# A change to a kernel

A Trainium2 kernel in raw Bass. Each change is traced through the code before it is run; then its result is given, and at the end why.

## The inputs

From the reference program:

~~~python
D_MODEL = 2048
BATCH = 1
SEQ = 256
DEPTH = 2
GRID_W = 64
CTX_LEN = 256
Q_BLOCK = 128
ROPE_THETA = 10000.0
EPS = 1e-6
ALPHA = (2 * DEPTH) ** 0.25
BETA = (8 * DEPTH) ** -0.25
N_EVEN = (DEPTH + 1) // 2
N_ODD = DEPTH // 2
CONV_WIDTH = D_MODEL // 2
CONV_SIZE = 3
MLA_HEADS = D_MODEL // 256
MLA_Q_RANK = 512
MLA_KV_RANK = 512
MLA_NOPE = 128
MLA_ROPE = 64
MLA_V = 128
MIX_EVEN = CONV_WIDTH + MLA_HEADS * MLA_V
EVEN_IN = 3 * CONV_WIDTH + MLA_Q_RANK + MLA_KV_RANK + MLA_ROPE + MIX_EVEN
GQA_HEAD_DIM = 128
GQA_HEADS = D_MODEL // GQA_HEAD_DIM
GQA_KV_HEADS = GQA_HEADS // 4
GQA_GROUP = GQA_HEADS // GQA_KV_HEADS
MIX_ODD = GQA_HEADS * GQA_HEAD_DIM
ODD_IN = MIX_ODD + 2 * GQA_KV_HEADS * GQA_HEAD_DIM + MIX_ODD
D_MIX = D_MODEL
GLA_W = D_MIX // 4
GDN_W = D_MIX // 4
DIFF_W = D_MIX // 2
GLA_HEADS = 4
GLA_DV = GLA_W // GLA_HEADS
GLA_DK = GLA_DV // 2
GLA_RANK = 16
GLA_TAU = 16.0
GDN_HEADS = 4
GDN_D = GDN_W // GDN_HEADS
CONV_K = 4
DIFF_HEADS = 4
CHUNK = 64
def setup_inputs(seed=0):
    out = dict(first_inputs(seed))
    for name, value in second_inputs(seed + 1).items():
        if name != "x":
            out[name + "_2"] = value
    return out
def setup_inputs(seed=0):
    import zlib
    import numpy as np
    out = dict(_drawn_inputs(seed))
    spreads = {}
    factors = {'ctx': 8.0,
     'c_ctx': 3.923,
     'b_mod': 8.0,
     'a_q_norm': 8.0,
     'a_w_qb': 8.0,
     'a_kv_norm': 8.0,
     'a_w_kvb': 3.843,
     'c_q_norm': 8.0,
     'c_k_norm': 8.0,
     'norm_w_2': 3.267,
     'b_ada_2': 3.562,
     'gla_b_lr_2': 8.0,
     'gla_norm_w_2': 8.0,
     'gdn_norm_w_2': 6.489,
     'diff_q_norm_w_2': 8.0,
     'diff_k_norm_w_2': 8.0,
     'diff_norm_w_2': 7.708}
    for name, (base, spread) in spreads.items():
        noise = np.random.default_rng([zlib.crc32(name.encode()), seed]).standard_normal(out[name].shape)
        drawn = base * np.exp(spread * noise) if base else spread * noise
        out[name] = __import__('jax').numpy.asarray(drawn.astype(out[name].dtype))
    for name, factor in factors.items():
        out[name] = (out[name] * factor).astype(out[name].dtype)
    return out
~~~

## The kernel

This version passes the check below. Parts that the changes do not touch are left out, as marked.

~~~python
from contextlib import ExitStack, contextmanager
import numpy as np
import concourse.bass as bass
from concourse import mybir
ALU = mybir.AluOpType
ACT = mybir.ActivationFunctionType
F32 = mybir.dt.float32
F32R = mybir.dt.float32r
I32 = mybir.dt.int32
U32 = mybir.dt.uint32
AX = mybir.AxisListType
P = 128
D = 2048
KT = D // P
SEQ = 256
CTX = 256
T = SEQ + CTX
DEPTH = 2
GRID_W = 64
EPS = 1e-6
ALPHA = (2 * DEPTH) ** 0.25
CONV_W = D // 2
CT = CONV_W // P
RANK = 512
RT = RANK // P
MLA_H = 8
ROPE_D = 64
MLA_DQ = P + ROPE_D
GQA_H = 16
GQA_KV = 4
GLA_H = 4
GLA_DK = 64
GLA_TAU = 16.0
GLR = 16
GDN_H = 4
DIFF_H = 4
CHUNK = 64
NCH = SEQ // CHUNK
LAM_INIT = [0.8 - 0.6 * float(np.exp(-0.3 * l)) for l in range(DEPTH)]
BW = 256
LEAD = 2
RAW, HALF = 4, 3
SHIFT_SCALE = 16
A_TILES = 49
X_PIECES, X_PIECE = 8, 1024
PHASES = [("ac_in", A_TILES), ("ax_in", A_TILES), ("ac_out", 16), ("ax_out", 16), ("cc_in", 8), ("cx_in", 40),
          ("c_out", 16), ("s_in2", 60), ("s_out2", 16), ("s_in3", 60), ("s_out3", 16)]
FIRST = {}
_b = 0
for _name, _n in PHASES:
    FIRST[_name] = (_b, _n)
    _b += _n
TILES = _b
class Tile:
    def __init__(self, q):
        self.q = q
        self.slot, self.up, self.bank = q % RAW, q % HALF, q % 2
        self.fill = 16 * (q // RAW + 1)
        self.split = self.done = q + 1
        self.uses = q // 2 + 1
        self.reuse = q - RAW + 1
def tile_of(phase, j):
    return Tile(FIRST[phase][0] + j)
VALUE_TILES = {"cc_in": range(4, 8), "cx_in": range(4, 8), "s_in2": [4, 5, 6, 7] + list(range(44, 52)),
               "s_in3": [4, 5, 6, 7] + list(range(44, 52))}
VALUE_NO = {}
for _name, _js in VALUE_TILES.items():
    for _j in _js:
        VALUE_NO[FIRST[_name][0] + _j] = len(VALUE_NO)
MOD_BLOCKS = [(0, j) for j in range(16, 24)] + [(1, j) for j in range(16)] + [(1, j) for j in range(16, 24)] + \
             [(2, j) for j in range(24)] + [(3, j) for j in range(24)]
GEMV_BLOCKS = 24
GEMV_UNITS = 8 * GEMV_BLOCKS
POOL_BLOCKS = MOD_BLOCKS[GEMV_BLOCKS:]
POOL_UNITS = 4 * len(POOL_BLOCKS)
# ... lines 76 to 84 stand in the diff
        tiles += [q] * (by(q) - len(tiles))
    assert len(tiles) == total
    return tiles
GEMV_TILE, POOL_TILE = unit_tiles(gemv_units_by, GEMV_UNITS), unit_tiles(pool_units_by, POOL_UNITS)
GEMV_AT, GEMV_COLS_AT, MOD_COLS_AT = {}, {}, {}
for _m in range(GEMV_UNITS):
    GEMV_AT.setdefault(max(GEMV_TILE[_m] - 2, 1), []).append(_m)
for _n in range(GEMV_BLOCKS):
    GEMV_COLS_AT[max(GEMV_TILE[8 * _n + 7] - 2, 1) + 1] = _n
for _p in range(len(POOL_BLOCKS)):
    _q = POOL_TILE[4 * _p + 3] - 1
    while _q in MOD_COLS_AT or _q in VALUE_NO or _q + 1 in GEMV_COLS_AT:
        _q += 1
    MOD_COLS_AT[_q] = _p
def own_bank(q):
    return any(FIRST[n][0] <= q < FIRST[n][0] + FIRST[n][1]
               for n in ("ac_out", "ax_out", "cc_in", "c_out", "s_out2", "s_out3"))
def columns_before(phase):
    return sum(q + 1 < FIRST[phase][0] for q in MOD_COLS_AT)
ROWS = {}
for _tile, _items in enumerate([
    [("b_mod", 96)],
    [("b_ada_2", 96), ("ln_g", 32)],
    [("ln_b", 32), ("norm_w_2", 32), ("a_q_norm", 4), ("a_kv_norm", 4), ("a_conv_w", 24),
     ("diff_lambda_2", 8), ("c_q_norm", 1), ("c_k_norm", 1), ("gla_norm_w_2", 2), ("gdn_norm_w_2", 2)],
    [("gdn_conv_w_2", 96), ("diff_q_norm_w_2", 2), ("diff_k_norm_w_2", 2), ("diff_norm_w_2", 4),
     ("gla_b_lr_2", 4)],
]):
    _at = _tile * P
    for _name, _n in _items:
        ROWS[_name] = (_at, _n)
        _at += _n
ROW_TILES = 4
def shape_constants():
    eye = np.eye(P, dtype=np.float32)
    def rotation(dim, group):
        r = np.zeros((P, P), np.float32)
        for g in range(0, dim, group):
            for i in range(group // 2):
                r[g + i, g + group // 2 + i] = -1.0
                r[g + group // 2 + i, g + i] = 1.0
        return r.T
    def tables(dim):
        rows, cols = np.arange(SEQ) // GRID_W, np.arange(SEQ) % GRID_W
        half = dim // 4
        inv = np.float32(10000.0) ** (-np.arange(half, dtype=np.float32) / np.float32(half))
        ang = np.zeros((P, SEQ), np.float32)
        for g, pos in enumerate((rows, cols)):
            a = pos.astype(np.float32)[None, :] * inv[:, None]
            ang[g * 2 * half:g * 2 * half + half] = a
            ang[g * 2 * half + half:(g + 1) * 2 * half] = a
        return np.cos(ang).astype(np.float32), np.sin(ang).astype(np.float32)
    s, c = np.arange(P)[:, None], np.arange(P)[None, :]
    same = (s // CHUNK) == (c // CHUNK)
    parts = {
        "ident": eye,
        "rot64": rotation(P, ROPE_D // 2),
        "rot128g": rotation(P, P // 2),
        "rot128": rotation(P, P),
        "incl": (same & (s <= c)).astype(np.float32),
        "causal": np.where(c <= s, 0.0, -1e30).astype(np.float32),
    }
    for lev in range(6):
        m = 1 << lev
        parts[f"level{lev}"] = ((s // (2 * m) == c // (2 * m)) & (s % (2 * m) < m) & (c % (2 * m) >= m)).astype(np.float32)
    parts["pick"] = np.zeros((P, 16), np.float32)
    parts["pick"][:, 7] = 1.0
    parts["keep"] = np.tile((np.arange(SEQ) % CHUNK != 0).astype(np.float32), (P, 1))
    parts["cos64"], parts["sin64"] = tables(ROPE_D)
    for table in (parts["cos64"], parts["sin64"]):
        table[ROPE_D:, 0:P] = table[0:ROPE_D, P:SEQ]
    parts["cos128"], parts["sin128"] = tables(P)
    parts["group_sum"] = (np.arange(P)[:, None] % 32 == np.arange(3)[None, :]).astype(np.float32)
    half = P // 2
    inv = np.float32(10000.0) ** (-np.arange(half, dtype=np.float32) / np.float32(half))
    parts["inv_freq"] = np.concatenate([inv, inv])[:, None].astype(np.float32)
    where, at = {}, 0
    for name, a in parts.items():
        where[name] = (at, a.shape[1])
        at += a.shape[1]
# ... lines 165 to 306 left out
def build(nc, io, out):
    with ExitStack() as ctx:
# ... lines 309 to 314 left out
        with ExitStack() as first:
            X, H, M, S, ring, E = [first.enter_context(nc.sbuf_tensor(name, shape, F32)) for name, shape in big]
# ... lines 317 to 325 left out
        mod = sb("mod", [P, 288])
# ... lines 327 to 534 left out
        X_STEPS = {"a_in": 0, "ac_out": 16, "ax_out": 20, "cc_in": 24, "cx_in": 28, "c_out": 32, "s_in2": 36,
                   "s_out2": 40, "s_in3": 44, "s_out3": 48}
# ... lines 537 to 540 left out
        def _(sp):
# ... lines 542 to 565 left out
            def load(tl, wv, col):
# ... lines 567 to 575 left out
                if tl.q == FIRST["ac_out"][0] + 4:
# ... lines 577 to 667 left out
        def _(act):
# ... lines 669 to 778 left out
            for s, phase in enumerate(("ac_in", "ax_in")):
                q0 = FIRST[phase][0]
# ... lines 781 to 848 left out
            for phase, chain in (("ac_out", Pace(turn_y())), ("ax_out", Pace(norm(0, XH, H_hi)))):
                for j in range(16):
                    upper(FIRST[phase][0] + j + LEAD)
# ... lines 852 to 857 left out
            def read_kv(phase, j):
                tl = tile_of(phase, j)
                first = SEQ if phase == "cc_in" else 0
                if j < 4:
                    result(tl, K1[:, j, first:first + SEQ])
                else:
                    result(tl, vtmp1[j % 2])
            def values_kv(phase, j):
                if j in VALUE_TILES[phase]:
                    t0 = 2 if phase == "cc_in" else 0
                    values(FIRST[phase][0] + j, V1[:, t0:t0 + 2, (j - 4) * P:(j - 3) * P])
            chain = Pace(norm(1, X256, M2))
            for j in range(8):
                if j:
                    read_kv("cc_in", j - 1)
                upper(FIRST["cc_in"][0] + j + LEAD)
# ... lines 874 to 934 left out
            for j in range(40):
                if j:
                    read_c(j - 1)
                upper(FIRST["cx_in"][0] + j + LEAD)
# ... lines 939 to 953 left out
            for j in range(16):
                upper(FIRST["c_out"][0] + j + LEAD)
# ... lines 956 to 991 left out
            for l in (2, 3):
# ... lines 993 to 1144 left out
                def values_s(j):
                    if 4 <= j < 8:
                        values(FIRST[ph][0] + j, GV[:, :, (j - 4) * P:(j - 3) * P])
                    elif 44 <= j < 52:
                        if j == 44:
                            after_p("y5_1", l)
                        values(FIRST[ph][0] + j, AV[:, :, (j - 44) * P:(j - 43) * P])
                chain = Pace(mixers())
                for j in range(60):
                    if j:
                        read_s(j - 1)
                    upper(FIRST[ph][0] + j + LEAD)
# ... lines 1157 to 1174 left out
                for j in range(16):
                    upper(FIRST[f"s_out{l}"][0] + j + LEAD)
# ... lines 1177 to 1188 left out
        def _(v):
# ... lines 1190 to 1349 left out
            for s, phase in enumerate(("ac_in", "ax_in")):
                q0 = FIRST[phase][0]
# ... lines 1352 to 1444 left out
            for phase, x, s, chain in (("ac_out", XH, 1, Pace(turn_y())), ("ax_out", X256, 0, Pace(norm(0, XH, H_hi)))):
                for j in range(16):
# ... lines 1447 to 1451 left out
                    lower(FIRST[phase][0] + j + LEAD)
                    mod_event(FIRST[phase][0] + j)
# ... lines 1454 to 1457 left out
            for j in range(8):
                chain.upto(2 * j)
                lower(FIRST["cc_in"][0] + j + LEAD)
                mod_event(FIRST["cc_in"][0] + j)
# ... lines 1462 to 1540 left out
            for j in range(40):
# ... lines 1542 to 1546 left out
                mod_event(FIRST["cx_in"][0] + j)
                chain.upto(2 * j)
                lower(FIRST["cx_in"][0] + j + LEAD)
# ... lines 1550 to 1555 left out
            def gains(l):
                nw, at = ROWS["norm_w_2"][0] + KT * (l - 2), MOD_AT[l]
                V(v.tensor_tensor(mod[:, at + KT:at + 2 * KT], mod[:, at + KT:at + 2 * KT], pcol[:, nw:nw + KT], ALU.mult))
# ... lines 1559 to 1574 left out
            for j in range(16):
                if j:
                    added("c_out", j - 1, X256, MOD_AT[1] + 2 * (2 * KT + j - 1))
                lower(FIRST["c_out"][0] + j + LEAD)
                mod_event(FIRST["c_out"][0] + j)
                if j == 4:
                    gains(2)
# ... lines 1582 to 1612 left out
            for l in (2, 3):
# ... lines 1614 to 1883 left out
                        diag = sc[:, :, tt * P:(tt + 1) * P]
                        V(v.tensor_tensor(diag, diag, cast(con("causal"), (P, 2, P)), ALU.add))
                        V(v.tensor_reduce(small[:, c:c + 2], sc[:, :, 0:n], AX.X, ALU.max))
                        rq = small[:, 32 + tt * 8 + 2 * (u // 2):34 + tt * 8 + 2 * (u // 2)]
                        step(VS, v.scalar_tensor_tensor(out=small[:, c + 2:c + 4], in0=small[:, c:c + 2], scalar=-1.0, in1=rq,
                                                    op0=ALU.mult, op1=ALU.mult), f"nm{u}", l)
                    def combine(u):
                        n, c = (u % 2 + 1) * P, 10 * (u % 2)
                        after_a(f"exp{u}", l)
                        V(v.reciprocal(small[:, c + 6:c + 8], small[:, c + 4:c + 6]))
                        V(v.tensor_scalar(small[:, c + 7:c + 8], small[:, c + 7:c + 8], small[:, 55:56], -1.0,
                                          ALU.mult, ALU.mult))
                        pp = df["P"][u % 2]
                        V(v.tensor_scalar(pp[:, 0, 0:n], pp[:, 0, 0:n], small[:, c + 6:c + 7], None, ALU.mult))
                        step(VS, v.scalar_tensor_tensor(out=pp[:, 0, 0:n], in0=pp[:, 1, 0:n], scalar=small[:, c + 7:c + 8],
                                                    in1=pp[:, 0, 0:n], op0=ALU.mult, op1=ALU.add), f"p{u}", l)
                    for u in range(9):
                        yield SLOT["attn"] + u
                        if u < 8:
                            top2(u)
                        if u:
                            combine(u - 1)
                    yield SLOT["diff_o"] + 1
                    head_rows(no + 5, f"diff{l}", df["rows8"], A[3][:, 0:SEQ], 1.0 / (2 * P),
                              more=1.0 - LAM_INIT[L])
                    yield SLOT["diff_obc"]
                    after_p("diff_obc", l)
                    o4 = df["o"].rearrange("p (h t) c -> p h t c", t=2)
                    for t in range(2):
                        for i in range(2):
                            V.mark(v.scalar_tensor_tensor(out=o4[:, 2 * i:2 * i + 2, t, :], in0=A_heads[:, 2 * i:2 * i + 2, :],
                                                          scalar=prm("diff_norm_w_2", 2 * L + t),
                                                          in1=o4[:, 2 * i:2 * i + 2, t, :], op0=ALU.mult, op1=ALU.mult))
                    V.settle()
                def conv(j):
                    results_read(v, ph, 8 + j)
                    if 12 * L + j >= 2:
                        v.wait_ge(conv_out, 12 * L + j - 1)
                    for tap in range(4):
                        w = prm("gdn_conv_w_2", 48 * L + 12 * tap + j)
                        src = DC[:, j, tap:tap + SEQ]
                        if tap == 0:
                            V(v.tensor_scalar(CA[:, j % 2, :], src, w, None, ALU.mult))
                        else:
                            ins = v.scalar_tensor_tensor(out=CA[:, j % 2, :], in0=src, scalar=w, in1=CA[:, j % 2, :],
                                                         op0=ALU.mult, op1=ALU.add)
                            if tap == 3:
                                ins.then_inc(conv_in, 1)
                            else:
                                V(ins)
                def attention_out(i):
                    ins = v.tensor_tensor(XH[:, 8 + 4 * i:12 + 4 * i, :], XH[:, 8 + 4 * i:12 + 4 * i, :],
                                          df["o"][:, 4 * i:4 * i + 4, :], ALU.mult)
                    if i == 0:
                        V(ins)
                    else:
                        step(VS, ins, "diff_m", l)
                        V.settle()
                    v.sem_inc(x_full, 1)
                def gated(g):
                    results_read(v, ph, 36 + g)
                    v.tensor_tensor(XH[:, g, :], XH[:, g, :], gt[g % 2], ALU.mult).then_inc(gate_used, 1)
                chain = Pace(mixers())
                for j in range(60):
                    if 37 <= j < 45:
                        gated(j - 37)
                    mod_event(FIRST[ph][0] + j)
                    chain.upto(2 * j)
                    lower(FIRST[ph][0] + j + LEAD)
                    if 10 <= j < 22:
                        conv(j - 10)
                    chain.upto(2 * j + 1)
                    if j == 57:
                        chain.upto(1000)
                        v.wait_ge(gate_used, 8 * (L + 1) + 2)
                        v.sem_inc(x_full, 2)
                        results_read(v, ph, 54, 55)
                        attention_out(0)
                for i in range(4):
                    low_part(X_STEPS[f"s_out{l}"] + i, quarter(MR256, i), quarter(XH, i), quarter(HR256, i))
                    if i == 0:
                        results_read(v, ph, 58, 59)
                        attention_out(1)
                if l == 2:
                    gains(3)
                for j in range(16):
                    if j:
                        added(f"s_out{l}", j - 1, X256, MOD_AT[l] + 2 * KT + j - 1)
                    lower(FIRST[f"s_out{l}"][0] + j + LEAD)
                    mod_event(FIRST[f"s_out{l}"][0] + j)
                added(f"s_out{l}", 15, X256, MOD_AT[l] + 2 * KT + 15)
                results_read(v, f"s_out{l}", 14, 15)
        @block.tensor
        def _(pe):
            pe.wait_ge(const_in, 48)
            pe.wait_ge(crow_in, 48)
            pe.transpose(A[1][:, 0:3 * KT], crow, ident[0:3 * KT, 0:3 * KT]).then_inc(crow_t, 1)
            pe.wait_ge(rows_in, 16 * len(ROWS))
            for t in range(ROW_TILES):
                ins = pe.transpose(A[0][:, t * P:(t + 1) * P], prow[:, t, :], ident)
            ins.then_inc(par_t, 1)
            pe.wait_ge(act_ready, 3)
            pe.wait_ge(g_own, 3)
            def grouped_columns(bank, at, rows, signal):
                for t in range(2):
                    ins = pe.matmul(bank[:, at + 3 * t:at + 3 * t + 3], rows[:, t * P:(t + 1) * P], con("group_sum"),
                                    start=True, stop=True)
                ins.then_inc(signal, 1)
            for b in range(SHIFT_SCALE):
                pe.wait_ge(first_full[b % 4], 16 * (b // 4 + 1))
                if b >= 2:
                    pe.wait_ge(first_rows, b - 1)
                for k in range(KT):
                    o = 32 * (k % 4)
                    ins = pe.matmul(G[2 * (b % 2)][o:o + 32, 0:BW], act_in[:, k, :], wide(b % 4)[:, k, :],
                                    start=(k < 4), stop=(k >= KT - 4))
                ins.then_inc(first_done, 1)
                pe.wait_ge(first_rows, b + 1)
                if b >= 2:
                    pe.wait_ge(first_used, b - 1)
                grouped_columns(A[2 + b % 2], 0, mod_rows[b % 2], first_cols)
                if b == 1:
                    pe.wait_ge(x_in, 32)
                    pe.wait_ge(par_c, 1)
                    for k in range(KT):
                        if k >= 2:
                            pe.wait_ge(x_c, k - 1)
                        for t in range(4):
                            ins = pe.transpose(A[k % 2][:, t * P:(t + 1) * P], xrow[:, t, k * P:(k + 1) * P], ident)
                        ins.then_inc(x_t, 1)
            def gemv_units(units):
                for m in units:
                    n, u = divmod(m, 8)
                    pe.wait_ge(gemv_full[m % 3], 16 * (m // 3 + 1))
                    if u == 0:
                        if n == 0:
                            pe.wait_ge(first_used, SHIFT_SCALE)
                        else:
                            pe.wait_ge(gemv_rows, n)
                    for i in range(2):
                        k = 2 * u + i
                        o = 32 * (k % 4)
                        ins = pe.matmul(A[3][o:o + 32, 0:BW], act_in[:, k, :], gemv_unit(m)[:, i, :],
                                        start=(k < 4), stop=(k >= KT - 4), skip_group_check=True)
                    ins.then_inc(gemv_used, 1)
            def after_first_half(q):
                if q in GEMV_COLS_AT:
                    n, tl = GEMV_COLS_AT[q], Tile(q - 1)
                    pe.wait_ge(gemv_rows, n + 1)
                    pe.wait_ge(bank_free[tl.bank], tl.uses + 1)
                    grouped_columns(G[tl.bank], BW, gemv_rows_at, gemv_cols)
                gemv_units(GEMV_AT.get(q, ()))
                if q - 1 in MOD_COLS_AT:
                    p = MOD_COLS_AT[q - 1]
                    tl = Tile(q - 1)
                    pe.wait_ge(pool_used, 4 * p + 4)
                    if own_bank(q):
                        bank = A[3]
                        pe.wait_ge(pool_out, p)
                    else:
                        bank = G[tl.bank]
                        pe.wait_ge(bank_free[tl.bank], tl.uses + 1)
                    for t in range(2):
                        ins = pe.transpose(bank[:, t * P:(t + 1) * P], mod_rows[p % 2][:, t * P:(t + 1) * P], ident)
                    ins.then_inc(pool_cols, 1)
                if q - 1 in VALUE_NO:
                    tl = Tile(q - 1)
                    pe.wait_ge(bank_free[tl.bank], tl.uses + 1)
                    src = value_source(q - 1)
                    for t in range(2):
                        ins = pe.transpose(G[tl.bank][:, SEQ + t * P:SEQ + (t + 1) * P], src[:, t * P:(t + 1) * P], ident)
                    ins.then_inc(v_turned, 1)
            def value_source(q):
                if q < FIRST["s_in2"][0]:
                    phase = "cc_in" if q < FIRST["cx_in"][0] else "cx_in"
                    return vtmp1[(q - FIRST[phase][0]) % 2]
                phase = "s_in2" if q < FIRST["s_in3"][0] else "s_in3"
                return gt[(q - FIRST[phase][0]) % 2]
# ... lines 2062 to 2084 left out
            def product(phase, hi, lo, x_no, chain=None):
                for j in range(FIRST[phase][1]):
                    q = FIRST[phase][0] + j
# ... lines 2088 to 2209 left out
            def four_sums(bank, four, first, last):
                for g in range(4):
                    ins = pe.matmul(bank[32 * g:32 * g + 32, 0:SEQ], mean[:, 0:32], four[:, g, :], start=first, stop=last,
# ... lines 2213 to 2233 left out
            def gqa():
# ... lines 2235 to 2260 left out
                for n in range(34):
# ... lines 2262 to 2292 left out
                    if n >= 2:
                        m, h_ = n - 2, (n - 2) // 2
                        after_a(f"c{m}")
                        if m == 0:
                            for j in VALUE_TILES["cx_in"]:
                                pe.wait_ge(v_out, VALUE_NO[FIRST["cx_in"][0] + j] + 1)
# ... lines 2299 to 2346 left out
            for l in (2, 3):
# ... lines 2348 to 2350 left out
                def mixers():
# ... lines 2352 to 2389 left out
                    for j in (4, 5, 6, 7):
                        pe.wait_ge(v_out, VALUE_NO[FIRST[ph][0] + j] + 1)
# ... lines 2392 to 2570 left out
                    def values2(u):
                        h, tt = u // 2, u % 2
                        after_a(f"pt{u}", l)
                        if tt == 0:
                            pe.wait_ge(v_out, VALUE_NO[FIRST[ph][0] + 45 + 2 * h] + 1)
# ... lines 2576 to 2623 left out
~~~

## The check

Each version is built for the chip and then run in the instruction-level simulator with its race detector on. The run must end, and the outputs must be finite and agree with the reference within bounds. A version can fail by a data race, a semaphore race, a deadlock, NaN or inf, wrong values, a read of memory that it has not written, or a refusal by the build. The simulator fills memory that was never written with NaN and refuses most reads of bytes that still belong to an earlier tile.

## Change 1, to the kernel above

~~~diff
--- before.py
+++ after.py
@@ -76,9 +76,11 @@
 def gemv_units_by(q):
     begin = [10 + 11 * n // 3 for n in range(GEMV_BLOCKS + 1)]
     return sum(min(8, max(0, -(-8 * (q + 1 - a) // (b - a)))) for a, b in zip(begin, begin[1:]))
+PAUSED = [FIRST[_name][0] + _j for _name in ("s_in2", "s_in3") for _j in [*range(-4, 2), *range(9, 25)]]
 def pool_units_by(q):
     first = max(0, min(q, 97) - 7)
-    return min(POOL_UNITS, first + 2 * max(0, q - 97) // 3)
+    working = max(0, q - 97) - sum(97 < p <= q for p in PAUSED)
+    return min(POOL_UNITS, first + 18 * working // 25)
 def unit_tiles(by, total):
     tiles = []
     for q in range(TILES):
~~~

### Trace

1. The single hunk has three parts.
 - It adds `PAUSED`, a list of tile numbers in and before `s_in2` and `s_in3`.
 - It adds `working`, which counts the tiles after 97 that are not paused.
 - It replaces `2 * max(0, q - 97) // 3` by `18 * working // 25`.
 No buffer, bank or semaphore is named. `POOL_TILE`, `MOD_COLS_AT` and `columns_before` are derived from the result.

2. Phase starts, summed from `PHASES`: `ac_in` 0, `ax_in` 49, `ac_out` 98, `ax_out` 114, `cc_in` 130, `cx_in` 138, `c_out` 178, `s_in2` 194, `s_out2` 254, `s_in3` 270, `s_out3` 330, and `TILES` = 346. `PAUSED` is therefore 190..195 and 203..218, then 266..271 and 279..294, which is 22 + 22 tiles. `FIRST` is filled before the list is built, so the names resolve.

3. Does `assert len(tiles) == total` still hold? `MOD_BLOCKS` has 8+16+8+24+24 = 80 entries, so `POOL_BLOCKS` has 56 and `POOL_UNITS` = 224. At q = 345, working = 248 − 44 = 204, and 18·204//25 = 146. Since 90 + 146 = 236, the `min` gives 224. The count never decreases, because working never falls. The last unit needs 134 after tile 97: working 187, q = 97+187+44 = 328. The build assertion closes.

4. Can two events land on one tile? `while _q in MOD_COLS_AT or _q in VALUE_NO or _q + 1 in GEMV_COLS_AT` still steps past every clash. The last block starts its search at 327, and the value tiles of `s_in3` end at 270+51 = 321, so 327 is free of them. The event fits within the 346 tiles.

5. Which columns does each consumer need? `POOL_BLOCKS` indices 0..7 are (1,16..23), 8..31 are (2,0..23) and 32..55 are (3,0..23). A block is `BW` = 256 wide, two columns of `mod`. `gains(l)` multiplies `mod[:, at + KT:at + 2 * KT]`, columns 16..31 of the layer, which are blocks 8..15 of it. `added` takes the gate from `2 * KT`. So `gains(2)` needs pool blocks 16..23 (96 units), and `gains(3)` needs blocks 40..47 (192 units).

6. `gains(2)` runs at `c_out` j = 4, just after `mod_event(182)`. At q = 182 working is 85, 18·85//25 = 61, and 151 units are done. The 96th unit was due near tile 106. This place closes. The layer-2 gate, blocks 24..31, needs 128 units: 38 past 97, working 53, q = 150, well before `s_out2`.

7. `gains(3)` stands on the vector queue under `if l == 2: gains(3)`, after the 60 trips of `s_in2` and before the first `mod_event(FIRST["s_out2"][0] + j)`. The last event ahead of it is thus `mod_event(253)`.
 - Old rule, block 47: 2w//3 ≥ 102 gives w = 153, q = 250, and its event at 249. That meets the deadline by three tiles.
 - New rule, block 47: 18w//25 ≥ 102 gives w = 142, q = 97+142+22 = 261, event at 260.
 - New rule, block 46: 98 more units, w = 137, q = 256, event at 255.
 - New rule, block 45: 94 more units, w = 131, q = 250, event at 249, in time.

8. Could a wait save blocks 46 and 47? Their `mod_event` calls follow `gains(3)` in the same vector program, so a wait inside `gains` for them could only block forever. The printed statement of `gains` has no wait. The body of `mod_event` is left out; by its place it delivers the columns to `mod`. Four scale columns of layer 3 are consequently read by `tensor_tensor` before their delivery.

9. What do those columns hold? No printed line initialises `mod`, and layer 3 has its own 48 of the 288 columns. They would hold the simulator's NaN fill, and the product is NaN. The later events at 255 and 260 overwrite it with a scale lacking `norm_w_2`, so even an unflagged NaN would leave wrong values in `s_in3`.

10. The norm for `s_in3` itself would have its raw columns by 261, before 270, so the missed deadline is the gain alone. It is fixed by program order and holds on every schedule. The forecast is a failure at `gains(3)`, first as NaN from unwritten columns, with wrong values as the alternative if the intermediate NaN is not flagged.

Verdict before the run: it produces NaN or inf (chance of passing: 6 in 100).

### Result

The version read memory that it had not written, or went out of bounds.

~~~text
RuntimeError: Attempt to read data for sbuf tensor mod (id: 25) accessed memory that's partially uninitialized
~~~

## Trying a fix

Step 7 already found this fault. The message's `mod` is the tensor that `gains(3)` reads before the events at 255 and 260. The `18 * working // 25` line set it off. A repair must bring block 47's event to 253 or earlier, counted by its `mod_event` call, while `PAUSED` stays.

~~~diff
--- before.py
+++ after.py
@@ -81,5 +81,5 @@
     first = max(0, min(q, 97) - 7)
     working = max(0, q - 97) - sum(97 < p <= q for p in PAUSED)
-    return min(POOL_UNITS, first + 18 * working // 25)
+    return min(POOL_UNITS, first + 18 * working // 23)
 def unit_tiles(by, total):
     tiles = []
~~~

Block 47 needs 102 units after tile 97. The new rate reaches them at working 131, tile 250, event 249, which is the old place. Block 46 moves to 247 and block 45 to 246, past the value tiles. The last event is 312. The risk is a denser schedule: two events stand side by side at 246 and 247, as in the failing version, and left-out waits may dislike other new places. The pauses stay whole, so passing is likely. Chance of passing: 84 in 100.

The patched version passed the check.

The run confirms that the new rate meets the deadline and that the denser events raise no fault the check sees; the patched version was not run on a chip. It cures the fault. It keeps `PAUSED` whole and raises the rate between pauses from 18/25 to 18/23 of a unit per working tile. "The `18 * working // 25` line set it off" puts the blame in the wrong place: 18/25 is above the old 2/3, and it is the 22 tiles of `PAUSED` before 253 that make the blocks late, which 18/25 does not make up. "A repair must bring block 47's event to 253 or earlier" is too strong: `gains(3)` could instead stand later in the `s_out2` loop, past `mod_event(261)`.

## Why change 1 failed

A consumer with no printed wait needs at least its place in program order: the last `mod_event` that its columns need must stand ahead of it on the vector queue. The rule comes from the code. Before the change the last needed event, at 249, stood ahead of `mod_event(253)`, the last call before `gains(3)`.

If the left-out `mod_event` delivers the columns as its place suggests, a chip would be harmed too: it would multiply stale columns, and the later events would overwrite them with scales lacking `norm_w_2`. Not run.

The trace in hindsight. The cause was reached, but the way the failure shows was forecast wrongly. Step 7 decided it: events 249, 255 and 260 recount correctly, and of these only 249 comes ahead of the last call, `mod_event(253)`.

Step 9, "the product is NaN", is false: the simulator refused the read of `mod`, so no product was formed. Step 10, "first as NaN from unwritten columns", is false for the same reason.

Step 8 rested on the left-out body of `mod_event`, and step 9 on no unseen line initialising `mod`. The message settles that `mod` was partly unwritten when read. It names no instruction, but the patched version changes only the rate and passes, which supports the late events as the reason.

To carry over. When a change moves the schedule that produces columns, by its rate or by pauses, recompute the event tile of the last block each consumer needs and compare it with that consumer's place in program order. Here a read ahead of the first write was met as a refused read, before any NaN could spread.
